# A change to a kernel

A Trainium2 kernel in Tile. Each change is traced through the code before it is run; then its result is given, and at the end why.

## The inputs

From the reference program:

~~~python
D_MODEL = 1024
BATCH = 1
SEQ = 512
DEPTH = 2
GRID_W = 64
NA_HEADS = 8
NA_HEAD_DIM = 64
NA_WIDTH = NA_HEADS * NA_HEAD_DIM
NA_ROWS = 8
NA_COLS = 16
Q_BLOCK_COLS = 16
KEY_BAND_COLS = Q_BLOCK_COLS + NA_COLS
N_COL_BLOCKS = GRID_W // Q_BLOCK_COLS
F_GROUPS = 4
F_GROUP_DIM = 128
F_WIDTH = F_GROUPS * F_GROUP_DIM
IN_COLS = 3 * NA_WIDTH + F_WIDTH + 2 * D_MODEL
D_FF = 2816
RMS_EPS = 1e-6
kernel_name = "hybrid_na_fnet_macaron_encoder"
_drawn_inputs = setup_inputs
def setup_inputs(seed: int = 0) -> dict:
    key = jax.random.key(seed)
    ks = jax.random.split(key, 20)
    L, D, F = DEPTH, D_MODEL, D_FF
    def w(k, shape, fan_in, mult=1.0):
        return jax.random.normal(k, shape, jnp.float32) * (mult * fan_in ** -0.5)
    def gain(k, shape):
        return 1.0 + 0.05 * jax.random.normal(k, shape, jnp.float32)
    return {
        "x": jax.random.normal(ks[0], (BATCH, SEQ, D), jnp.float32),
        "ffn1_norm": gain(ks[1], (L, D)),
        "ffn1_w_in": w(ks[2], (L, D, 2 * F), D),
        "ffn1_w_out": w(ks[3], (L, F, D), F),
        "mix_norm": gain(ks[4], (L, D)),
        "mix_w_in": w(ks[5], (L, D, IN_COLS), D),
        "mix_gate_bias": 0.1 * jax.random.normal(ks[6], (L, 2, D), jnp.float32),
        "na_rpb": 0.5 * jax.random.normal(ks[7], (L, NA_HEADS, 2 * NA_ROWS - 1, 2 * NA_COLS - 1), jnp.float32),
        "na_w_out": w(ks[8], (L, NA_WIDTH, D), NA_WIDTH),
        "f_w_out": w(ks[9], (L, F_WIDTH, D), F_WIDTH),
        "mix_w_o": w(ks[10], (L, D, D), D),
        "ffn2_norm": gain(ks[11], (L, D)),
        "ffn2_w_in": w(ks[12], (L, D, 2 * F), D),
        "ffn2_w_out": w(ks[13], (L, F, D), F),
        "final_norm": gain(ks[14], (D,)),
    }
def setup_inputs(seed=0):
    import zlib
    import numpy as np
    out = dict(_drawn_inputs(seed))
    spreads = {}
    factors = {'mix_gate_bias': 2.792}
    for name, (base, spread) in spreads.items():
        noise = np.random.default_rng([zlib.crc32(name.encode()), seed]).standard_normal(out[name].shape)
        drawn = base * np.exp(spread * noise) if base else spread * noise
        out[name] = __import__('jax').numpy.asarray(drawn.astype(out[name].dtype))
    for name, factor in factors.items():
        out[name] = (out[name] * factor).astype(out[name].dtype)
    return out
~~~

## The kernel

This version passes the check below. Parts that the changes do not touch are left out, as marked.

~~~python
from contextlib import ExitStack, nullcontext
import numpy as np
import concourse.bass as bass
import concourse.tile as tile
from concourse import mybir
from concourse._compat import with_exitstack
F32 = mybir.dt.float32
F32R = mybir.dt.float32r
BF16 = mybir.dt.bfloat16
I32 = mybir.dt.int32
AF = mybir.ActivationFunctionType
ALU = mybir.AluOpType
AX = mybir.AxisListType
P = 128
D = 1024
T = 512
L = 2
DT = D // P
# ... lines 19 to 21 left out
ROWS, GW, CB = 8, 64, 8
NH, DH = 8, 64
EPS = 1e-6
NEG = -1.0e30
# ... lines 26 to 37 stand in the diff
CHUNK = (((0, 1, 10), (2, 3, 4, 5), (6, 7, 8, 9)), ((11, 12, 13), (14, 15, 16, 17), (18, 19, 20, 21)))
PLACE = {f: (h, c, i) for h in range(2) for c in range(3) for i, f in enumerate(CHUNK[h][c])}
def _granules():
    names, at = [], {}
    def put(*key):
        at[key] = len(names)
# ... lines 44 to 80 left out
):
    nc = tc.nc
    V, S, G, PE = nc.vector, nc.scalar, nc.gpsimd, nc.tensor
    cp = ctx.enter_context(tc.tile_pool(name="cp", bufs=1))
    sp = ctx.enter_context(tc.tile_pool(name="sp", bufs=1))
    np_ = ctx.enter_context(tc.tile_pool(name="np", bufs=1))
    wp = ctx.enter_context(tc.tile_pool(name="wp", bufs=1))
    kp = ctx.enter_context(tc.tile_pool(name="kp", bufs=1))
    pp = ctx.enter_context(tc.tile_pool(name="pp", bufs=8, space=bass.MemoryType.PSUM))
    dp = ctx.enter_context(tc.tile_pool(name="dp", bufs=2, space=bass.MemoryType.DRAM))
    uid = [0]
    def nm(s):
        uid[0] += 1
        return f"{s}_{uid[0]}"
    def slot(dt=F32, s="k", shape=(4, 256)):
        return kp.tile([P, *shape], dt, tag="k", name=nm(s), bufs=23)
    def hilo(s):
        t = slot(F32R, s, (2, T))
        return t[:, 0, :], t[:, 1, :]
    def bank(s="ps"):
        return pp.tile([P, T], F32, tag="ps", name=nm(s))
# ... lines 102 to 107 left out
    ones = cp.tile([P, 1], F32, tag="ones", name="ones")
# ... lines 109 to 113 left out
    for _ in range(WARM):
        PE.matmul(pw, warm[:, 0:P], warm, start=True, stop=True)
    class Raw:
        def __init__(self, key, n=1024, plus=None):
            self.key, self.n, self.plus, self.t = key, n, plus, None
        def load(self, parts=1):
            if self.t is None:
                self.t = raw_pool[0](self.n)
                for c in range(0, self.n, self.n // parts):
                    cs = slice(c, c + self.n // parts)
                    nc.sync.dma_start(out=self.t[:, cs], in_=wst[GRAN_AT[self.key]][:, cs])
                if self.plus:
                    G.dma_start(out=self.t, in_=wst[GRAN_AT[self.plus]][:, 0 : self.n], accum_op=ALU.add)
    class Item:
        def __init__(self, raw, add=None, neg=False, stage=0, parts=1, pieces=1, then=None, op=ALU.add, kept=False):
# ... lines 129 to 134 left out
        def prep(self):
            n = self.raw.n
            if self.kept:
                hi, lo = slot(F32R, "whi", (1024,))[:, 0:n], slot(F32R, "wlo", (1024,))[:, 0:n]
            else:
                hi = wp.tile([P, 1024], F32R, tag="whi", name=nm("whi"), bufs=3)[:, 0:n]
                lo = wp.tile([P, 1024], F32R, tag="wlo", name=nm("wlo"), bufs=3)[:, 0:n]
            t = self.raw.t
            if self.add:
                V.tensor_tensor(t, t, self.add.t, self.op)
            if self.neg:
                S.activation(hi, t, AF.Copy, scale=-1.0)
                V.scalar_tensor_tensor(lo, t, -1.0, hi.bitcast(F32), ALU.mult, ALU.subtract)
            else:
                for c in range(0, n, n // self.parts):
                    cs = slice(c, c + n // self.parts)
                    self.last = split(hi[:, cs], lo[:, cs], t[:, cs])
            if self.then:
                G.dma_start(out=t, in_=wst[GRAN_AT[self.then]][:, 0:n], accum_op=ALU.add)
            self.out = (hi, lo)
    def stage_items():
        items, st = [], 0
        def add(*a, **k):
            items.append(Item(*a, stage=st, **k))
        def strassen(s, name, idx, sizes, order, dma=False):
            r = {}
            for q, q2 in (("a", None), ("b", None), ("c", "a"), ("d", "c")):
                r[q] = [
                    Raw((s, name(q), idx, g), n, q2 and (s, name(q2), idx, g)) for g, n in enumerate(sizes)
                ]
            d2 = [Raw((s, name("d"), idx, g), n) for g, n in enumerate(sizes)]
            for m in order:
                for g in range(len(sizes)):
                    a, b, c, d = [r[q][g] for q in "abcd"]
                    if m == 1:
                        add(a, neg=True)
                    elif m == 2:
                        add(b)
                    elif m == 3:
                        add(d, None if dma else b)
                    elif m == 4:
                        add(d2[g])
                    elif m == 5:
                        add(d, then=a.key if dma else None)
                    elif m == 6:
                        add(d, None if dma else a, then=b.key if dma else None)
                    else:
                        add(c)
        def out_sizes(c):
            return (1024, 512) if c == 0 else (1024, 1024)
        def ffn(s):
            first = not items
            for g in range(4):
                add(Raw((s, "cl", g)), parts=2 if first and g < 2 else 1, pieces=2 if first and g == 0 else 1)
            for j in range(NB):
                order = (1, 2, 5, 6, 7, 3, 4) if s == (0, 1) and j == 0 else (1, 5, 6, 2, 7, 3, 4)
                strassen(s, lambda q: q, j, (1024, 1024), order)
            for order in ((1,), (2,), (5, 6, 7, 3), (4,)):
                for c in range(3):
                    strassen(s, lambda q: "o" + q, c, out_sizes(c), order)
        for l in range(L):
            ffn((l, 1))
# ... lines 197 to 204 stand in the diff
                add(Raw((s, "um", g)), Raw((s, "un", g)), op=ALU.subtract)
            for g in range(8):
                add(Raw((s, "qk", g)))
# ... lines 208 to 218 stand in the diff
            ffn((l, 2))
        return items
    class Stream:
        def __init__(self):
            self.items = stage_items()
            self.pos = self.loaded = self.prepped = 0
            self.stage = 0
        def fetch(self, to):
            n = len(self.items)
            while self.loaded < min(to, n) and self.items[self.loaded].stage <= self.stage:
                self.items[self.loaded].load()
                self.loaded += 1
# ... lines 231 to 246 stand in the diff
    ws = Stream()
    raw_pool = [None]
    def mm3(ps, lh, ll, rh, rl, start, stop, again=False):
        PE.matmul(ps, lh, rh, start=start, stop=False, skip_group_check=again)
        PE.matmul(ps, lh, rl, start=False, stop=False, skip_group_check=again)
        PE.matmul(ps, ll, rh, start=False, stop=stop, skip_group_check=again)
    def split(hi, lo, src, scale=None):
        if scale is None:
            S.activation(hi, src, AF.Copy)
            return V.tensor_tensor(lo, src, hi.bitcast(F32), ALU.subtract)
        S.activation(hi, src, AF.Copy, scale=scale)
        return V.scalar_tensor_tensor(lo, src, scale, hi.bitcast(F32), ALU.mult, ALU.subtract)
    def small(s, n=8):
        return sp.tile([P, 8], F32, tag=s, name=nm(s), bufs=2)[:, 0:n]
# ... lines 261 to 265 left out
        for _ in range(3):
# ... lines 267 to 272 left out
    class Norm:
# ... lines 274 to 283 left out
        def squares(self, i, j, bs=(0, 1)):
            for tb in [2 * j + b for b in bs]:
                junk = sp.tile([P, T], BF16, tag="junk", name=nm("junk"), bufs=2)
                k = 4 * i + tb
                S.activation(junk, x[:, tb, i * T : (i + 1) * T], AF.Square, accum_out=self.ssq[:, k : k + 1])
# ... lines 289 to 292 left out
        def given(self, i, k, src):
# ... lines 294 to 296 left out
            for j in range(2):
                if (i, j) not in self.raw:
                    self.raw[i, j] = slot(F32, "xr")
                V.tensor_scalar(self.raw[i, j][:, k, :], src[:, j * 256 : (j + 1) * 256], g, None, ALU.mult)
        def later(self, *quads):
            self.due += quads
        def settle(self):
# ... lines 304 to 309 stand in the diff
            raw = self.raw[i, j] = slot(F32, "xr")
            for k2 in range(2):
                tr = bank("tr").rearrange("p (a b) -> p a b", a=2)
                for k in range(2):
                    d = (4 * i + 2 * k2 + k) * P
                    for b in range(2):
                        src = self.xn[2 * j + b] if self.mix else x[:, 2 * j + b, :]
                        PE.transpose(tr[:, k, b * P : (b + 1) * P], src[:, d : d + P], ident)
# ... lines 318 to 333 stand in the diff
        def inverse(self, tb):
            a, b = self.ssq[:, tb : tb + 1], self.ssq[:, 4 + tb : 5 + tb]
            e, f = small("e", 1), small("ef", 1)
            V.tensor_scalar(e, a, 1.0 / D, EPS, ALU.mult, ALU.add)
            V.tensor_scalar(f, e, -0.5, None, ALU.mult)
# ... lines 339 to 349 left out
        def roots(self, a, n):
            ms, self.r, t = small("ms", n), small("r", n), small("rt", n)
            V.tensor_tensor(ms, self.ssq[:, a : a + n], self.ssq[:, 4 + a : 4 + a + n], ALU.add)
            yield
            V.tensor_scalar(ms, ms, 1.0 / D, EPS, ALU.mult, ALU.add)
            yield
            yield from rsqrt(ms, self.r, t)
# ... lines 357 to 360 left out
    def product(ps, acts, kts, start, stop=True, again=False, hook=None, by_block=False):
        h, l, off = acts
        i = 0
        if by_block:
            w = [ws.next() for _ in range((len(kts) + 1) // 2)]
            for b in range(2):
                for i, kt in enumerate(kts):
                    c, z = slice(off + b * P, off + (b + 1) * P), slice(i % 2 * T, (i % 2 + 1) * T)
# ... lines 369 to 374 stand in the diff
            n = min(2, len(kts) - i)
            wh = wh.rearrange("p (a b) -> p a b", b=T)
            wl = wl.rearrange("p (a b) -> p a b", b=T)
            for b in range(2):
                for k in range(n):
                    c = slice(off + b * P, off + (b + 1) * P)
                    lh, ll = h[:, kts[i + k], c], l[:, kts[i + k], c]
                    mm3(
                        ps[b], lh, ll, wh[:, k, :], wl[:, k, :], start and i + k == 0,
                        stop and i + k == len(kts) - 1, again,
                    )
            if hook and i == 0:
                hook()
            i += n
    def product_T(ps, acts, start, again=False):
        h, l, off = acts
        for g in range(2):
            wh, wl = [z.rearrange("p (a b c) -> p a b c", a=2, c=P) for z in ws.next()]
            for cb in range(4):
                to = ps[cb // 2][:, cb % 2 * 256 : cb % 2 * 256 + 256]
                for k in range(2):
                    kt = 2 * g + k
                    mh, ml = h[:, kt, off : off + 256], l[:, kt, off : off + 256]
                    first = start and kt == 0
# ... lines 399 to 404 left out
    def parts(src, s):
        h, l = slot(F32R, s + "h"), slot(F32R, s + "l")
        split(h, l, src)
        return h, l, 0
# ... lines 409 to 417 left out
    def stage_ffn(norm, nxt, late):
        hx, lx = norm.h, norm.l
        at = {}
# ... lines 421 to 451 left out
        raw = norm.raw
# ... lines 453 to 458 left out
        first = norm.idx == 0
        if not first:
            norm.rstd()
        with tc.manual_schedule(engines={mybir.EngineType.DVE, mybir.EngineType.Activation}) if first else nullcontext():
# ... lines 463 to 478 left out
        acts = {
            1: (hx[0], lx[0], 0), 2: (hx[1], lx[1], 0), 3: (hx[1], lx[1], 256), 4: (hx[0], lx[0], 256),
            5: t1, 6: t2, 7: t3,
        }
# ... lines 483 to 517 left out
        def update(ps, i, j, sign, bs=(0, 1)):
            for b in bs:
                v = x[:, 2 * j + b, i * T : (i + 1) * T]
                V.scalar_tensor_tensor(v, ps[b], 0.5 * sign, v, ALU.mult, ALU.add)
# ... lines 522 to 533 left out
        made = {}
        def make(i):
            if i < len(steps) and i not in made:
                m, c, f = steps[i]
                made[i] = hl(f(), c, f"c{m}")
# ... lines 539 to 551 left out
        for jb in range(NB):
            f0 = 2 + 4 * jb
            if first and jb == 0:
                with tc.manual_schedule(engines={mybir.EngineType.DVE, mybir.EngineType.Activation}):
# ... lines 556 to 560 left out
                    s1 = snap(pa)
# ... lines 562 to 566 left out
            else:
                pa, pb, s1, sb = two(jb)
# ... lines 569 to 580 left out
            times(z2, [sb[:, 0, :], sb[:, 1, :]], 1)
            if jb == NB - 1:
                make(0)
                make(1)
# ... lines 585 to 602 stand in the diff
            )
            if i == 0:
                settle_at()
# ... lines 606 to 613 stand in the diff
            if i == 6 and not late and not nxt.mix:
                nxt.quad(0, 0)
            if m == 4 and c == 1:
                update(ps[1], 1, 0, 1)
# ... lines 618 to 641 left out
            elif late:
# ... lines 643 to 645 left out
                ):
# ... lines 647 to 672 left out
                    scaled(nxt, 0)
                    for _ in chain[1]:
                        pass
                    scaled(nxt, 1, 0)
                    whole(nxt, 1, 1)
# ... lines 678 to 685 stand in the diff
        c = slice(0, D) if i is None else slice(i * T, (i + 1) * T)
        return ob[tb][:, c], x[:, tb, c], gf[0][:, c], out[:, tb, c]
    def gained(tb, i):
        if tb not in ob:
            ob[tb] = slot(F32, "o", (D,))
        o_, v, g, _ = half(tb, i)
        V.tensor_tensor(o_, v, g, ALU.mult)
    def scaled(norm, tb, i=None):
        o_, _, _, to = half(tb, i)
        S.activation(o_, o_, AF.Copy, scale=norm.inv[tb])
        (S if i is not None else nc.sync).dma_start(out=to, in_=o_)
    def whole(norm, tb, i):
        o_, v, g, to = half(tb, i)
# ... lines 699 to 704 stand in the diff
        dfs = mp.tile([P, 2, 2, KC + HALF], F32R, tag="dft", name=nm("dft"), bufs=1)
        fc = mp.tile([P, C_N], F32R, tag="fc", name=nm("fc"), bufs=1)
        hx, lx = norm.h, norm.l
        xs = [(norm.h[i][:, k, :], norm.l[i][:, k, :]) for i in range(2) for k in range(4)]
        def wide(w):
            for k in range(2):
                c = slice(k * T, (k + 1) * T)
                yield w[0][:, c], w[1][:, c]
        def proj_T():
            ps = bank()
            wh, wl = ws.next()
            for kt in range(DT):
# ... lines 717 to 773 stand in the diff
            for g, kts in enumerate(UK):
                wh, wl = [z.rearrange("p (a b) -> p a b", b=UC) for z in ws.next()]
                for n, kt in enumerate(kts):
                    i, k = divmod(kt, 4)
                    for b in range(2):
                        c = slice(b * P, (b + 1) * P)
                        mm3(
                            ps[b][:, 0:UC], hp[i][0][:, k, c], hp[i][1][:, k, c], wh[:, n, :], wl[:, n, :],
                            kt == 0, kt == DT - 1,
# ... lines 783 to 788 stand in the diff
            V.tensor_tensor(t[32:34, 0:UC], px[0:2, 0:UC], t[0:2, 0:UC].bitcast(F32), ALU.subtract)
            ux.append(t)
            for b in range(2):
                t = slot(F32R, "ue", (2, UC))
                split(t[:, 0, :], t[:, 1, :], ps[b][:, 0:UC])
                ue.append(t)
            ps = pair("uo")
            for g in range(2):
                wh, wl = [z.rearrange("p (a b) -> p a b", b=HALF) for z in ws.next()]
                for b in range(2):
                    c = slice(b * P, (b + 1) * P)
                    for k in range(4):
                        mm3(
                            ps[b][:, 0:HALF], hm[g][0][:, k, c], hm[g][1][:, k, c], wh[:, k, :], wl[:, k, :],
                            g == 0 and k == 0, g == 1 and k == 3,
                        )
            for b in range(2):
# ... lines 806 to 812 stand in the diff
            for z in (0, *highs):
                S.activation(t[z : z + 4, 0:KC], ps[0:4, 0:KC], AF.Copy)
            V.tensor_tensor(t[lows : lows + 4, 0:KC], ps[0:4, 0:KC], t[0:4, 0:KC].bitcast(F32), ALU.subtract)
            return t
        def four_pos():
            alt = fc[0:34, C_K : C_K + KC]
            for gp in range(3):
                cs = slice(gp * P, (gp + 1) * P) if gp < 2 else slice(HALF, UC)
                ps = bank()
                to = ps[0 : cs.stop - cs.start, 0:KC]
# ... lines 823 to 831 left out
            for gp in range(2):
                cs = slice(gp * P, (gp + 1) * P)
                ps = bank()
                to = ps[:, 0:HALF]
# ... lines 836 to 840 left out
        def four_ch():
            px = bank()
            for gp in range(2):
                a = fc[:, C_ALT + 4 * gp : C_ALT + 4 * gp + 4]
                for z in range(2):
                    PE.matmul(px[0:4, 0:KC], a, ce[gp][:, z, :], start=gp == 0 and z == 0, stop=False)
            PE.matmul(px[0:4, 0:KC], fc[0:36, C_X4 : C_X4 + 4], cx[0][0:36, 0:KC], start=False, stop=True)
            p64.append(low_rows(px, "p64", 64, (32,)))
            for gp in range(2):
                ps = bank()
# ... lines 851 to 876 stand in the diff
            (qh, ql), (kh, kl) = q[hp], k[hp]
            ps = [bank(), bank()]
            for jj in range(2):
                j = 2 * pr + jj
                ks = slice(BAND[j] * 64, BAND[j] * 64 + 256)
                qs = slice(j * P, (j + 1) * P)
                for i, (a, b) in enumerate(((qh, kh), (qh, kl), (ql, kh))):
                    for e in range(2):
                        r = slice(64 * e, 64 * e + 64)
                        PE.matmul(
                            ps[e][:, jj * 256 : (jj + 1) * 256], a[r, qs], b[r, ks], start=i == 0, stop=i == 2
                        )
            s_ = [tmp(s="s"), tmp(s="s")]
# ... lines 890 to 912 stand in the diff
            for jj in range(2):
                pt = bank()
                for e in range(2):
                    for c in range(2):
                        PE.transpose(
# ... lines 918 to 920 left out
                hi, lo = hilo("p")
# ... lines 922 to 924 left out
        def att_out(i, p_):
            hp, pr = divmod(i, 2)
            po = bank()
            hs = slice(hp * P, (hp + 1) * P)
            for jj in range(2):
                ph, pl = p_[jj]
                for c in range(2):
                    vh, vl = [vch[BAND[2 * pr + jj] + 2 * c][:, z, :] for z in range(2)]
                    cs = slice(c * 256, (c + 1) * 256)
                    mm3(po[:, jj * 256 : jj * 256 + 256], vh[:, hs], vl[:, hs], ph[:, cs], pl[:, cs], c == 0, c == 1)
            oh, ol = [z.rearrange("p (r a c) -> p a r c", r=ROWS, a=4)[:, 2 * pr : 2 * pr + 2] for z in o[hp]]
# ... lines 936 to 940 left out
        def att_step(i):
            if 0 <= i - 2 < 8:
                att_out(i - 2, pt_.pop(i - 2))
            if 0 <= i - 1 < 8:
                pt_[i - 1] = att_trans(sc.pop(i - 1))
            if i < 8:
                sc[i] = att_scores(i)
        fs, ns = {}, {}
        def f_fill():
            w64 = slot(F32R, "w64", (1024,))
            G.memset(w64.bitcast(F32), 0.0)
            r64 = slot(F32, "r64", (1024,))
            nc.sync.dma_start(out=r64[0:4], in_=wst[GRAN_AT[(l, 0), "fx", 0]][0:4])
            for z in (0, 64):
# ... lines 955 to 961 stand in the diff
                    pe, po = bank(), bank()
                    for gp in range(2):
                        c = slice(gp * T + cb * P, gp * T + cb * P + P)
                        mm3(pe[:, 0:KC], eh[:, c], el[:, c], pf[gp][:, 0, :], pf[gp][:, 1, :], gp == 0, False)
                    c = slice(i * T + cb * P, i * T + cb * P + P)
# ... lines 967 to 977 left out
        def n_rows(w, cb):
            ps = bank()
            for kt, (h_, l_) in enumerate(o):
                wh, wl = w[kt // 2]
                c = slice(kt % 2 * T + cb * P, kt % 2 * T + cb * P + P)
                mm3(ps, wh[:, c], wl[:, c], h_, l_, kt == 0, kt == 3)
            return ps
        def fill_n(i, w):
            for cb in range(4):
# ... lines 987 to 993 stand in the diff
                        to[:, cb, :], src[cb // 2][:, cb % 2 * 256 : cb % 2 * 256 + 256], AF.Tanh,
                        scale=0.5, bias=gb[:, l, which, 4 * i + cb : 4 * i + cb + 1],
                    )
                return to
            def arg(src, which):
                t = src.rearrange("p a (b c) -> p (a b) c", b=2)
                return tanh(t, [src[:, 0, :], src[:, 1, :]], which)
            def gated(t, y, j):
# ... lines 1002 to 1008 stand in the diff
            def with_f(t, j):
                gated(t, fs, j)
                gf[j] = t
                both(j)
            def with_n(t, j):
                if (i, 0) in ns:
# ... lines 1015 to 1021 stand in the diff
                    s1 = snap(pa)
                elif m == 5:
                    pb = pair("B")
                    product_T(pb, acts[5], True)
                    sb = snap(pb)
                elif m == 6:
                    product_T(pa, acts[6], False, again=True)
                    s2 = snap(pa)
                elif m == 2:
# ... lines 1031 to 1037 stand in the diff
                    with_f(arg(sb, 1), 1)
                elif m == 3:
                    product_T(pb, acts[3], False, again=True)
                    less(pb, s2)
                    with_n(arg(s2, 0), 1)
                else:
                    product_T(pa, acts[4], False, again=True)
# ... lines 1045 to 1051 stand in the diff
                for j in (1, 0):
                    g = ga[j][:, cb, :]
# ... lines 1054 to 1065 stand in the diff
            for z in range(2):
                src = bass.AP(
                    tensor=vd.tensor, offset=vd.offset + (b + z) * 8 * 2 * T,
                    ap=[[GW * 2 * T, ROWS], [2 * T, 8], [1, 2 * T]],
                )
                nc.sync.dma_start(out=t[64 * z : 64 * z + 64].bitcast(F32), in_=src.bitcast(F32))
# ... lines 1072 to 1096 stand in the diff
            for z in range(2):
                V.tensor_tensor(t[z], p[z], q[z], ALU.subtract)
                yield t
            V.tensor_tensor(t[0], t[0], t[1], ALU.add)
            yield t
# ... lines 1102 to 1105 left out
        def low(h, src, s):
            l_ = slot(F32R, s + "l")
            V.tensor_tensor(l_, src, h.bitcast(F32), ALU.subtract)
            return h, l_, 0
        with tc.manual_schedule(engines={mybir.EngineType.DVE, mybir.EngineType.Activation}):
# ... lines 1111 to 1118 left out
            h2 = high(t12, "t2")
            next(third)
            acts[6] = low(h2, t12, "t2")
            t3, _ = next(third)
# ... lines 1123 to 1135 stand in the diff
        merge(1, ga1, gf1, w)
        m10, m11 = ga1
        pa = pair("wA")
        product(pa, a1, K4, True)
# ... lines 1140 to 1152 left out
        product(pa, a6, K4, False, again=True)
        put(pa, 0, 1, -1)
        a4 = combo(m10, m10, m00, ALU.subtract, "m4")
        product(pa, a7, K4, False, again=True)
# ... lines 1157 to 1159 left out
        product(pb, a3, K4, False, again=True)
        put(pb, 0, 1, 1)
        nxt.squares(0, 1)
        product(pa, a4, K4, False, again=True, hook=lambda: nxt.quad(0, 1))
        put(pa, 1, 0, 1)
        nxt.squares(1, 0)
        nxt.later((1, 1), (1, 0))
    def put(ps, i, j, sign):
# ... lines 1168 to 1173 stand in the diff
        return scope_pool[0].tile([P, 1024], F32, tag="raw", name=nm("raw"), bufs=9)[:, 0:n]
    def mix_raw(n):
        return slot(F32, "raw", (1024,))[:, 0:n]
    scope_pool = [None]
    def swap_pools(kind, fetch=True):
        if scope[0]:
            scope[0].close()
        scope[0] = ExitStack()
        name = nm("stage")
# ... lines 1183 to 1191 stand in the diff
    S.dma_start(out=gb, in_=gbias)
    V.tensor_single_scalar(gb, gb, 0.5, ALU.mult)
    swap_pools(0, False)
    norm = Norm(0)
    with tc.manual_schedule(engines={mybir.EngineType.SP}):
        for kts in ((0,), (1,), (2, 3), (4, 5), (6, 7)):
            src = slot(F32, "xt", (2, T))[:, 0 : len(kts), :]
# ... lines 1199 to 1207 left out
    for l in range(L):
        nxt = Norm(3 * l + 1)
        stage_ffn(norm, nxt, False)
        norm, nxt = nxt, Norm(3 * l + 2)
        stage_mixer(l, norm, nxt)
        norm, nxt = nxt, Norm(3 * l + 3)
        stage_ffn(norm, nxt, l == L - 1)
        norm = nxt
# ... lines 1216 to 1248 left out
        _, v, u, ga, gf = np.split(wi, [1024, 1536, 2048, 3072], axis=1)
# ... lines 1250 to 1254 left out
        first, last = ug[..., 0:64], np.zeros((DT, P, 4, 64), np.float32)
# ... lines 1256 to 1267 left out
        first, last = wf[:, 0:64], np.zeros((4, 64, D), np.float32)
# ... lines 1269 to 1291 left out
    hi = _round12(a)
# ... lines 1293 to 1299 left out
    dft = np.stack(_pair(full)).reshape(2, 2, P, KC + HALF).transpose(0, 2, 1, 3)
# ... lines 1301 to 1304 left out
    for at, f in ((C_COS, np.cos), (C_SIN, np.sin)):
# ... lines 1306 to 1309 left out
        gp, a = divmod(g, 2)
# ... lines 1311 to 1316 left out
    return np.ascontiguousarray(dft), four, np.eye(P, dtype=np.float32)
# ... lines 1318 to 1325 left out
        ws = np.clip(qc - 8, 0, 48)
# ... lines 1327 to 1344 left out
    dft, four, ident = _constants()
# ... lines 1346 to 1355 left out
~~~

## The check

Each version is built for the chip and then run in the instruction-level simulator with its race detector on. The run must end, and the outputs must be finite and agree with the reference within bounds. A version can fail by a data race, a semaphore race, a deadlock, NaN or inf, wrong values, a read of memory that it has not written, or a refusal by the build. The simulator fills memory that was never written with NaN and refuses most reads of bytes that still belong to an earlier tile. Tile gives a tile its slot at its first write; tiles of one tag take their slots in the order in which the code first writes them, while other ready work may be reordered; a deadlock over slots is found when the kernel is built.

## Change 1, to the kernel above

~~~diff
--- before.py
+++ after.py
@@ -26,12 +26,14 @@
 WARM = 9
 AHEAD = 2
 ORDER = (1, 5, 2, 6, 7, 3, 4)
-FETCH = 8
+ORDER_0 = (1, 2, 5, 6, 7, 3, 4)
+FETCH = (8, 4)
 BAND = (0, 1, 3, 4)
 HALF = T // 2
 KC = HALF + 2
 UC = HALF + 4
 UK = ((0, 1, 2), (3, 4, 5), (6, 7))
+VG = (2, 3, 0, 1)
 C_COS, C_SIN, C_ALT, C_X, C_X4, C_K = 0, 256, 512, 520, 776, 780
 C_N = C_K + KC
 NB = 5
@@ -197,8 +199,8 @@
             st += 1
             s = (l, 0)
             two = (1024, 1024)
-            for g in range(4):
-                add(Raw((s, "v", g)), kept=True)
+            for g in VG:
+                add(Raw((s, "v", g)), kept=g == VG[0])
             for g in range(3):
                 add(Raw((s, "up", g), UC * len(UK[g]), (s, "uq", g)))
             for g in range(2):
@@ -208,11 +210,12 @@
             for i in range(2):
                 add(Raw((s, "fp", i), 1024, (s, "fq", i)))
                 add(Raw((s, "fp", i)), Raw((s, "fq", i)), op=ALU.subtract)
-            st += 1
+            strassen(s, lambda q: "g" + q, 0, two, ORDER_0[0:2], True)
             for g in range(2):
                 add(Raw((s, "n", 0, g)))
-            for i in range(2):
-                strassen(s, lambda q: "g" + q, i, two, ORDER, True)
+            st += 1
+            strassen(s, lambda q: "g" + q, 0, two, ORDER_0[2:], True)
+            strassen(s, lambda q: "g" + q, 1, two, ORDER, True)
             for g in range(2):
                 add(Raw((s, "n", 1, g)))
             strassen(s, lambda q: "w" + q, 0, two, ORDER, True)
@@ -231,16 +234,16 @@
         def prep(self, to):
             n = len(self.items)
             while self.prepped < min(to, n) and self.items[self.prepped].stage <= self.stage:
-                self.fetch(self.prepped + FETCH)
+                self.fetch(self.prepped + FETCH[self.stage % 2])
                 self.items[self.prepped].prep()
                 self.prepped += 1
         def enter(self, stage):
             self.stage = stage
-            self.fetch(self.prepped + FETCH)
+            self.fetch(self.prepped + FETCH[stage % 2])
         def finish_stage(self):
             self.prep(len(self.items))
-        def next(self):
-            self.prep(self.pos + 1 + AHEAD)
+        def next(self, ahead=AHEAD):
+            self.prep(self.pos + 1 + ahead)
             it = self.items[self.pos]
             self.pos += 1
             return it.out
@@ -304,6 +307,9 @@
             while self.due:
                 self.quad(*self.due.pop(0))
         def quad(self, i, j):
+            for _ in self.quad_steps(i, j, True):
+                pass
+        def quad_steps(self, i, j, whole=False):
             self.tiles(i)
             js = slice(j * 256, (j + 1) * 256)
             hq, lq = self.h[i][:, :, js], self.l[i][:, :, js]
@@ -318,16 +324,22 @@
                 for k in range(2):
                     kt = 2 * k2 + k
                     S.activation(raw[:, kt, :], tr[:, k, :], AF.Copy, scale=self.gain(4 * i + kt))
-            split(hq, lq, raw)
-        def scale(self, j):
-            with tc.high_priority():
-                for _ in self.roots(2 * j, 2):
-                    pass
+            yield
+            if whole:
+                split(hq, lq, raw)
+                return
+            S.activation(hq, raw, AF.Copy)
+            yield
+            V.tensor_tensor(lq, raw, hq.bitcast(F32), ALU.subtract)
+        def scale(self, j, i, by_dve=False):
             for b in range(2):
-                t = self.xn[2 * j + b] = slot(F32, "xn", (D,))
-                for i in range(2):
-                    c = slice(i * T, (i + 1) * T)
-                    S.activation(t[:, c], x[:, 2 * j + b, c], AF.Copy, scale=self.r[:, b : b + 1])
+                if 2 * j + b not in self.xn:
+                    self.xn[2 * j + b] = slot(F32, "xn", (D,))
+                t, v = [z[:, i * T : (i + 1) * T] for z in (self.xn[2 * j + b], x[:, 2 * j + b, :])]
+                if by_dve:
+                    V.tensor_scalar(t, v, self.r[:, b : b + 1], None, ALU.mult)
+                else:
+                    S.activation(t, v, AF.Copy, scale=self.r[:, b : b + 1])
         def gain(self, kt):
             c = self.idx * DT + kt
             return gn[:, c : c + 1]
@@ -369,6 +381,8 @@
                     wh, wl = w[i // 2]
                     last = stop and i == len(kts) - 1
                     mm3(ps[b], h[:, kt, c], l[:, kt, c], wh[:, z], wl[:, z], start and i == 0, last, again)
+                if hook and b == 0:
+                    hook()
             return
         while i < len(kts):
             wh, wl = ws.next()
@@ -585,18 +599,46 @@
             product(pa, acts[4], K4, False, again=True)
             times(z1, pa, 0)
             late_at += [(z2, 1, f0, 4), (z1, 0, f0, 4)]
+        def last_part(i, to):
+            written.append(tc.manual_schedule(engines=WRITTEN))
+            written[-1].__enter__()
+            raw_pool[0] = mix_raw
+            ws.enter(ws.stage + 1)
+            n = [list(range(len(CHUNK[0][c]))) for c in range(3)]
+            def root():
+                make(i + 2)
+                for _ in nxt.roots(2, 2):
+                    pass
+            product(to, made.pop(i), n[0], False, False, True, hook=root)
+            def scaled_half():
+                for k in (1, 0):
+                    nxt.scale(1, k)
+            product(to, made.pop(i + 1), n[1], False, False, True, hook=scaled_half)
+            update(ps[1], 1, 0, 1)
+            nxt.quad(1, 1)
+            lower = []
+            def between():
+                lower.append(nxt.quad_steps(0, 1))
+                next(lower[0])
+            product(to, made.pop(i + 2), n[2], False, True, True, by_block=True, hook=between)
+            update(to, 1, 0, 1, (0,))
+            nxt.squares(1, 0, (0,))
+            next(lower[0])
+            update(to, 1, 0, 1, (1,))
+            nxt.squares(1, 0, (1,))
+            for _ in lower[0]:
+                pass
         ps = {}
         for i, (m, c, _) in enumerate(steps):
             make(i)
             if i:
                 make(i + 1)
+            if m == 4 and nxt.mix:
+                last_part(i, ps[7])
+                break
             key = {6: 1, 4: 7}.get(m, m)
             if key not in ps:
                 ps[key] = pair(f"o{key}")
-            if m == 4 and c == 0 and nxt.mix:
-                make(i + 2)
-                ws.finish_stage()
-                swap_pools(1)
             product(
                 ps[key], made.pop(i), list(range(len(CHUNK[0][c]))), c == 0 and m in (1, 2, 3, 5, 7), c == 2,
                 m in (4, 6), by_block=late and i == len(steps) - 1,
@@ -606,8 +648,6 @@
             if m == 4 and c == 0 and not late:
                 with tc.manual_schedule(engines={mybir.EngineType.DVE, mybir.EngineType.Activation}):
                     make(i + 2)
-                    if nxt.mix:
-                        nxt.scale(1)
                     nxt.quad(1, 1)
                     nxt.quad(0, 1)
             make(i + 2)
@@ -678,8 +718,7 @@
             else:
                 update(ps[7], 1, 0, 1)
                 nxt.squares(1, 0)
-                if not nxt.mix:
-                    nxt.later((1, 0))
+                nxt.later((1, 0))
     gf = [None]
     ob = {}
     def half(tb, i=None):
@@ -699,6 +738,7 @@
         V.scalar_tensor_tensor(o_, v, norm.inv[tb], g, ALU.mult, ALU.mult)
         nc.sync.dma_start(out=to, in_=o_)
     def stage_mixer(l, norm, nxt):
+        swap_pools(1)
         mp = mix_pool[0]
         def tmp(dt=F32, s="x"):
             return mp.tile([P, T], dt, tag="tmp", name=nm(s), bufs=8)
@@ -717,57 +757,64 @@
                 c = slice(kt * P, (kt + 1) * P)
                 mm3(ps, wh[:, c], wl[:, c], *xs[kt], kt == 0, kt == DT - 1)
             return ps
-        def parted(ps, s, order, **n):
-            hi, lo = hilo(s)
-            src = ps.rearrange(f"p (r b c) -> p {order}", r=ROWS, **n)
-            hv, lv = [z.rearrange(f"p ({order}) -> p {order}", r=ROWS, **n) for z in (hi, lo)]
-            split(hv, lv, src)
-            return hi, lo
         vd = dp.tile([T, 2, T], F32R, tag="vd", name=nm("vd"))
+        hp, hm, ex = [], [], []
         def proj_V():
             pss = {}
-            w = []
-            def some(cs, g):
+            w = {}
+            def some(cs, g, first, last):
                 for k, (wh, wl) in enumerate(wide(w[g])):
                     kt = 2 * g + k
                     for c in cs:
                         lh, ll = [z[:, c * P : (c + 1) * P] for z in xs[kt]]
-                        mm3(pss[c], lh, ll, wh, wl, kt == 0, kt == DT - 1)
+                        mm3(pss[c], lh, ll, wh, wl, first and k == 0, last and k == 1)
             def done(c):
                 t = slot(F32R, "v", (2, T))
                 split(t[:, 0, :], t[:, 1, :], pss[c])
                 nc.sync.dma_start(out=vd[c * P : (c + 1) * P].bitcast(F32), in_=t.bitcast(F32))
-            norm.scale(0)
+            ws.prep(ws.pos + 3)
+            for _ in norm.roots(0, 2):
+                pass
+            norm.scale(0, 0, True)
+            norm.scale(0, 1)
             pss[2], pss[3] = bank(), bank()
-            for g in range(4):
-                w.append(ws.next())
-                some((2, 3), g)
-                if g in (1, 2):
-                    norm.quad(g - 1, 0)
+            low = []
+            for n, g in enumerate(VG):
+                w[g] = ws.next(min(AHEAD, 3 - n))
+                some((2, 3), g, n == 0, n == 3)
+                if n >= 2:
+                    low.append(norm.quad_steps(n - 2, 0))
+                    next(low[-1])
+                    next(low[-1])
+            for z in low:
+                for _ in z:
+                    pass
+            folds = [slot(F32, "ht"), slot(F32, "ht")]
+            for i in range(2):
+                a, b, t = norm.raw[i, 0], norm.raw[i, 1], folds[i]
+                V.tensor_tensor(t[:, :, 1:HALF], a[:, :, 1:HALF], b[:, :, HALF - 1 : 0 : -1], ALU.add)
+                V.tensor_copy(t[:, :, 0:1], a[:, :, 0:1])
+                hp.append(parts(t, "hp"))
             done(2)
             done(3)
-            fold()
             pss[0], pss[1] = bank(), bank()
-            for g in range(4):
-                some((0, 1), g)
+            for n, g in enumerate(VG[::-1]):
+                some((0, 1), g, n == 0, n == 3)
+                if n == 0:
+                    for i in range(2):
+                        e = sp.tile([P, 4, 2], F32R, tag=f"ex{i}", name=nm("ex"), bufs=1)
+                        for z, src in enumerate((hx, lx)):
+                            S.activation(e[:, :, z : z + 1], src[i][:, :, HALF : HALF + 1], AF.Copy)
+                        ex.append(e)
+                if n in (0, 1):
+                    ws.prep(ws.pos + 1 + n)
+                if n > 1:
+                    a, b = norm.raw[n - 2, 0], norm.raw[n - 2, 1]
+                    V.tensor_tensor(a[:, :, 1:HALF], a[:, :, 1:HALF], b[:, :, HALF - 1 : 0 : -1], ALU.subtract)
+                    hm.append(parts(a, "hm"))
+            ws.prep(ws.pos + 3)
             done(0)
             done(1)
-        hp, hm, ex = [], [], []
-        def fold():
-            for i in range(2):
-                a, b = norm.raw[i, 0], norm.raw[i, 1]
-                e = slot(F32R, "ex", (4, 2))
-                for z, src in enumerate((hx, lx)):
-                    S.activation(e[:, :, z : z + 1], src[i][:, :, HALF : HALF + 1], AF.Copy)
-                ex.append(e)
-                t = slot(F32, "ht")
-                V.tensor_tensor(t[:, :, 1:HALF], a[:, :, 1:HALF], b[:, :, HALF - 1 : 0 : -1], ALU.add)
-                V.tensor_copy(t[:, :, 0:1], a[:, :, 0:1])
-                V.tensor_tensor(a[:, :, 1:HALF], a[:, :, 1:HALF], b[:, :, HALF - 1 : 0 : -1], ALU.subtract)
-                for src, to in ((t, hp), (a, hm)):
-                    h, l_ = slot(F32R, "hh"), slot(F32R, "hl")
-                    split(h, l_, src)
-                    to.append((h, l_))
         ue, uo, ux = [], [], []
         def proj_U():
             ps, px = pair("ue"), bank("ux")
@@ -783,6 +830,7 @@
                         )
                     PE.matmul(px[0:2, 0:UC], ex[i][:, k, :], wh[:, n, :], start=kt == 0, stop=False)
                     PE.matmul(px[0:2, 0:UC], ex[i][:, k, :], wl[:, n, :], start=False, stop=kt == DT - 1)
+            ws.prep(ws.pos + 2)
             t = tmp(F32R, s="ux")
             G.memset(t.bitcast(F32), 0.0)
             S.activation(t[0:2, 0:UC], px[0:2, 0:UC], AF.Copy)
@@ -806,7 +854,10 @@
                 t = slot(F32R, "uo", (2, HALF))
                 split(t[:, 0, :], t[:, 1, :], ps[b][:, 0:HALF])
                 uo.append(t)
-        ce, co, cx, pf, qf, p64 = [], [], [], [], [], []
+        ce, co, cx, p64 = [], [], [], []
+        pq = mp.tile([P, 2, 2, KC + HALF], F32R, tag="dft", name=nm("pq"), bufs=1)
+        pf = [pq[:, gp, :, 0:KC] for gp in range(2)]
+        qf = [pq[:, gp, :, KC:] for gp in range(2)]
         def low_rows(ps, s, lows, highs=()):
             t = tmp(F32R, s=s)
             G.memset(t.bitcast(F32), 0.0)
@@ -851,26 +902,27 @@
                 to = ps[:, 0:KC]
                 mm3(to, fc[:, C_COS : C_COS + P], fc[:, C_COS + P : C_COS + 2 * P], ce[gp][:, 0, :], ce[gp][:, 1, :], True, False)
                 PE.matmul(to, fc[0:36, C_X + gp * P : C_X + gp * P + P], cx[0][0:36, 0:KC], start=False, stop=True)
-                t = slot(F32R, "pf", (2, KC))
-                split(t[:, 0, :], t[:, 1, :], to)
-                pf.append(t)
+                split(pf[gp][:, 0, :], pf[gp][:, 1, :], to)
                 ps = bank()
                 to = ps[:, 0:HALF]
                 mm3(to, fc[:, C_SIN : C_SIN + P], fc[:, C_SIN + P : C_SIN + 2 * P], co[gp][:, 0, :], co[gp][:, 1, :], True, True)
-                t = slot(F32R, "qf", (2, HALF))
-                split(t[:, 0, :], t[:, 1, :], to)
-                qf.append(t)
+                split(qf[gp][:, 0, :], qf[gp][:, 1, :], to)
         o, q, k, bms = [], {}, {}, {}
         def proj_q(hp):
-            q[hp] = parted(proj_T(), "q", "b r c", b=4)
+            q[hp] = hilo("q")
+            hv, lv = [z.rearrange("p (j r c) -> p j r c", j=4, r=ROWS) for z in q[hp]]
+            split(hv, lv, proj_T().rearrange("p (r j c) -> p j r c", r=ROWS, j=4))
         def proj_k(hp):
-            k[hp] = parted(proj_T(), "k", "b r c", b=8)
+            k[hp] = hilo("k")
+            hv, lv = [z.rearrange("p (b r c) -> p b r c", b=8, r=ROWS) for z in k[hp]]
+            split(hv, lv, proj_T().rearrange("p (r b c) -> p b r c", r=ROWS, b=8))
             o.append(hilo("o"))
         def bias_for(hp):
             bms[hp] = []
             for e in range(2):
                 res = mp.tile([P, 3, 256], F32, tag="bm", name=nm("bm"), bufs=4)
                 nc.sync.dma_start(out=res, in_=near[l, 2 * hp + e])
+                G.tensor_single_scalar(res, res, DH**0.5, ALU.mult)
                 bms[hp].append(res)
         def att_scores(i):
             hp, pr = divmod(i, 2)
@@ -890,23 +942,23 @@
             nmx = sp.tile([P, 4], F32, tag="nmx", name=nm("nmx"), bufs=4)
             sm = sp.tile([P, 4], F32, tag="sm", name=nm("sm"), bufs=4)
             rs = sp.tile([P, 4], F32, tag="rs", name=nm("rs"), bufs=4)
-            for e in range(2):
-                near_ = bms[hp][e][:, pr : pr + 2, :].rearrange("p a b -> p (a b)")
-                V.scalar_tensor_tensor(s_[e], ps[e], DH**-0.5, near_, ALU.mult, ALU.add)
-                V.tensor_reduce(
-                    nmx[:, 2 * e : 2 * e + 2], s_[e].rearrange("p (a k) -> p a k", a=2), AX.X, ALU.max, negate=True
+            quarters = [(e, jj, slice(jj * 256, (jj + 1) * 256), 2 * e + jj) for e in range(2) for jj in range(2)]
+            for e, jj, c, z in quarters:
+                V.tensor_tensor_reduce(
+                    s_[e][:, c], ps[e][:, c], bms[hp][e][:, pr + jj, :], -(DH**-0.5), 3.0e38, ALU.add, ALU.min,
+                    nmx[:, z : z + 1],
                 )
-            for e in range(2):
-                for jj in range(2):
-                    c, z = slice(jj * 256, (jj + 1) * 256), 2 * e + jj
-                    S.activation(
-                        s_[e][:, c], s_[e][:, c], AF.Exp, bias=nmx[:, z : z + 1], accum_out=sm[:, z : z + 1]
-                    )
-                V.reciprocal(rs[:, 2 * e : 2 * e + 2], sm[:, 2 * e : 2 * e + 2])
-                se = s_[e].rearrange("p (a k) -> p a k", a=2)
-                V.tensor_tensor(
-                    se, se, rs[:, 2 * e : 2 * e + 2].unsqueeze(2).to_broadcast([P, 2, 256]), ALU.mult
+            for e, jj, c, z in quarters:
+                S.activation(
+                    s_[e][:, c], s_[e][:, c], AF.Exp, scale=-1.0, bias=nmx[:, z : z + 1], accum_out=sm[:, z : z + 1]
                 )
+                if jj:
+                    V.reciprocal(rs[:, 2 * e : 2 * e + 2], sm[:, 2 * e : 2 * e + 2])
+            se = s_[0].rearrange("p (a k) -> p a k", a=2)
+            V.tensor_tensor(se, se, rs[:, 0:2].unsqueeze(2).to_broadcast([P, 2, 256]), ALU.mult)
+            for jj in range(2):
+                c = slice(jj * 256, (jj + 1) * 256)
+                S.activation(s_[1][:, c], s_[1][:, c], AF.Copy, scale=rs[:, 2 + jj : 3 + jj])
             return s_
         def att_trans(s_):
             res = []
@@ -955,7 +1007,7 @@
                 S.activation(w64[z : z + 4], r64[0:4], AF.Copy)
             V.tensor_tensor(w64[32:36], r64[0:4], w64[0:4].bitcast(F32), ALU.subtract)
             for i in range(2):
-                (eh, el), (oh, ol) = ws.next(), ws.next()
+                (eh, el), (oh, ol) = ws.next(), ws.next(AHEAD - 1)
                 for cb in range(4):
                     if cb % 2 == 0:
                         fs[i, cb // 2] = slot(F32, "fs", (2, T))
@@ -987,7 +1039,7 @@
                 if cb % 2 == 0:
                     ns[i, cb // 2] = slot(F32, "ns", (2, T))
                 S.activation(ns[i, cb // 2][:, cb % 2, :], n_rows(w, cb), AF.Copy)
-        def gate_block(i, acts, after):
+        def gate_block(i, acts, order, after, ga, gf):
             def tanh(to, src, which):
                 for cb in range(4):
                     S.activation(
@@ -1002,7 +1054,6 @@
                 for q in range(2):
                     v = t[:, 2 * q : 2 * q + 2, :]
                     V.scalar_tensor_tensor(v, v, 1.0, y[i, q][:, :, j * 256 : (j + 1) * 256], ALU.add, ALU.mult)
-            gf, ga = [None, None], [None, None]
             def both(j):
                 if (i, 0) in ns and gf[j] is not None and ga[j] is not None:
                     V.tensor_tensor(ga[j], ga[j], gf[j], ALU.add)
@@ -1015,7 +1066,7 @@
                     gated(t, ns, j)
                 ga[j] = t
                 both(j)
-            for m in ORDER:
+            for m in order:
                 if m == 1:
                     pa = pair("A")
                     product_T(pa, acts[1], True)
@@ -1031,7 +1082,10 @@
                     pc = pair("C")
                     product_T(pc, acts[2], True)
                     less(pc, s1)
-                    with_n(arg(s1, 0), 0)
+                    t = arg(s1, 0)
+                    if i == 0:
+                        yield
+                    with_n(t, 0)
                 elif m == 7:
                     product_T(pa, acts[7], False, again=True)
                     less(pa, sb)
@@ -1045,7 +1099,7 @@
                     with_f(tanh(slot(F32, "ga"), pa, 1), 0)
                 if m in after:
                     after[m]()
-            return ga, gf
+                yield
         def merge(i, ga, gf, w):
             for cb in range(4):
                 ps = n_rows(w, cb)
@@ -1054,12 +1108,13 @@
                     V.scalar_tensor_tensor(g, g, 1.0, ps[:, j * 256 : (j + 1) * 256], ALU.add, ALU.mult)
             for j in (1, 0):
                 V.tensor_tensor(ga[j], ga[j], gf[j], ALU.add)
-        proj_V()
         for z in range(2):
             tc.keep_in_program_order(G.dma_start(out=dfs[:, z], in_=dft[z]))
         tc.keep_in_program_order(G.dma_start(out=fc, in_=four))
+        proj_V()
         bias_for(0)
         proj_U()
+        S.activation(small("rt", 1), ones, AF.Exp)
         vch = {}
         for b in range(7):
             t = vch[b] = slot(F32R, "vc", (2, T))
@@ -1072,25 +1127,38 @@
         proj_q(0)
         four_pos()
         proj_k(0)
+        proj_q(1)
+        att_step(0)
         four_ch()
-        proj_q(1)
-        for hq in range(3):
-            bias_for(hq + 1)
-            att_step(2 * hq)
-            proj_k(hq + 1)
-            att_step(2 * hq + 1)
-            if hq < 2:
-                proj_q(hq + 2)
+        bias_for(1)
+        proj_k(1)
+        att_step(1)
+        proj_q(2)
+        bias_for(2)
+        att_step(2)
+        proj_k(2)
+        att_step(3)
+        proj_q(3)
+        bias_for(3)
+        att_step(4)
+        proj_k(3)
+        att_step(5)
         f_rows = f_fill()
+        acts = {1: (hx[0], lx[0], 0), 2: (hx[1], lx[1], 0), 3: (hx[1], lx[1], 256), 4: (hx[0], lx[0], 256)}
+        ga0, gf0, ga1, gf1 = [None, None], [None, None], [None, None], [None, None]
+        block = gate_block(0, acts, ORDER_0, {6: lambda: fourth()}, ga0, gf0)
         for i, n in ((6, 3), (7, 3), (8, 2)):
             for _ in range(n):
                 next(f_rows)
+            if i == 8:
+                next(block)
             att_step(i)
         for _ in f_rows:
             pass
         swap_pools(0)
+        next(block)
         att_step(9)
-        acts = {1: (hx[0], lx[0], 0), 2: (hx[1], lx[1], 0), 3: (hx[1], lx[1], 256), 4: (hx[0], lx[0], 256)}
+        written.pop().__exit__(None, None, None)
         B = {(i, j): [z[i].bitcast(F32)[:, :, j * 256 : (j + 1) * 256] for z in (hx, lx)] for i in range(2) for j in range(2)}
         def minus(p, q, s):
             t = [slot(F32, s), slot(F32, s)]
@@ -1123,13 +1191,16 @@
             w = [ws.next(), ws.next()]
             h3 = high(t3, "t3")
             acts[7] = low(h3, t3, "t3")
-        fill_n(0, w)
         def fourth():
             V.tensor_tensor(t12, B[1, 0][0], t12, ALU.subtract)
             V.tensor_tensor(t12, t12, B[1, 0][1], ALU.add)
             split(hx[0][:, :, 256:512], lx[0][:, :, 256:512], t12)
-        m00, m01 = gate_block(0, acts, {6: fourth})[0]
-        ga1, gf1 = gate_block(1, acts, {})
+        fill_n(0, w)
+        for _ in block:
+            pass
+        m00, m01 = ga0
+        for _ in gate_block(1, acts, ORDER, {}, ga1, gf1):
+            pass
         a1 = parts(m00, "m1")
         a5 = combo(m00, m00, m01, ALU.subtract, "m5")
         w = [ws.next(), ws.next()]
@@ -1168,6 +1239,8 @@
         for b in range(2):
             v = x[:, 2 * j + b, i * T : (i + 1) * T]
             V.scalar_tensor_tensor(v, ps[b], 0.5 * sign, v, ALU.mult, ALU.add)
+    written = []
+    WRITTEN = {mybir.EngineType.DVE, mybir.EngineType.Activation, mybir.EngineType.PE}
     scope = [None]
     mix_pool = [None]
     def ffn_raw(n):
@@ -1183,9 +1256,8 @@
         scope_pool[0] = scope[0].enter_context(tc.tile_pool(name=name, bufs=1, reuse_waits="tile"))
         if kind:
             mix_pool[0] = scope_pool[0]
-            raw_pool[0] = mix_raw
-        else:
-            raw_pool[0] = ffn_raw
+            return
+        raw_pool[0] = ffn_raw
         if fetch:
             ws.enter(ws.stage + 1)
     S.dma_start(out=gn, in_=gains)
~~~

### Trace

1. Hunks in order.
- Constants: `ORDER_0`, `FETCH = (8, 4)`, `VG`.
- `stage_items`: V granules go in order 2, 3, 0, 1, only granule 2 `kept`; gate block 0 is split around `n 0`, and the stage step moves.
- Stream: `FETCH` by parity of stage, `next(ahead)`.
- Norm: `quad_steps` generator; `scale(j, i, by_dve)` on one half.
- `product`: hook inside `by_block`.
- `stage_ffn`: `last_part` replaces the three m = 4 trips and opens a written order for DVE, ACT and PE.
- Mixer: new `proj_V`, folds, `ex` in pool `sp`, `pq` in tag `dft`, rewritten softmax, new projection order, `gate_block` as a generator, `swap_pools(1)` at mixer entry.

2. Does the stream still match its consumers? The stage 1 tail is fp0, fp0−fq0, fp1, fp1−fq1, g m1 (2), g m2 (2), n0 (2). `f_fill` takes 4. The first `next(block)` runs m = 1 and takes 2. The second runs m = 2, takes 2 and stops at the inner `yield`. Then `w = [ws.next(), ws.next()]` takes n0. The remaining order is 5, 6, 7, 3, 4, as in `ORDER_0[2:]`. The eight projections run q0 k0 q1 k1 q2 k2 q3 k3, the granule order. Counts agree.

3. Does the split call break the raw updates? The second call makes fresh Raw objects. m5 loads d with c and then adds a; m6 then adds b; m3 reads the result; m4 uses `d2`. m1 and m2 only need a and b. The chain 5, 6, 3 is intact.

4. Stage parity: FFN stages are even and mixer stages odd (0, 1, 2, 3, 4), since `ffn((l, 2))` and the next `ffn((l, 1))` share a stage. In `last_part`, six FFN items remain. With `prepped = pos + 2` and eight fetched ahead, all six are already loaded through `ffn_raw`. Then `ws.enter` allows mixer raws through `mix_raw`. `swap_pools(1)` returns before a second `enter`. No stage is skipped.

5. Could the three `whi` slots lock under written order? In `by_block`, two `next()` calls prepare p, p+1, v2, v3. v2 is kept in `kp`, so `wp` holds exactly three. In `proj_V`, v3, v0, v1 fill the three; `min(AHEAD, 3 - n)` gives targets 3, 4, 4, 4, so nothing further is prepared. The second pass consumes 1, 0, 3, 2; `ws.prep(ws.pos + 1)` comes after granule 1's last matmul, the next after granule 0's. `f_fill` holds two and uses `AHEAD - 1` for the second, so again three. No slot waits on a later instruction there.

6. The n0 pair is taken inside the later DVE/ACT block with the default lookahead, so the m5 second item waits for n0's first slot, freed in `fill_n`. Does `fill_n`'s PE work wait on ACT behind that item? It needs four banks before any evacuation; `pa` holds two and `pc` at most two, leaving four. PE is no longer in written order after `written.pop()`. It can finish, so no cycle.

7. `last_part` values. `make(i + 1)` precedes the break and `root` makes i + 2. Products have start False; the last has stop True. `ps[1]` updates x(1, 0) once and `to` updates both blocks once. `roots(2, 2)` reads token blocks 2 and 3, which m = 4 does not alter. `scale(1, 1)` and `scale(1, 0)` fill both halves of xn[2], xn[3] before `quad(1, 1)` and `quad_steps(0, 1)`. The hook between blocks fires once, at b = 0, so `lower` has one entry. The `to` bank 0 is finished when read: its own group ended before block b = 1, in another bank.

8. V accumulation. First trip n = 0, g = 2, k = 0 has start; middle trip g = 0 has neither; last n = 3, g = 1, k = 1 has stop. Reversed: start at g = 1, stop at g = 2. `xs[2 * g + k]` matches the granule. Columns 256 to 511 come from quads (1,1), (0,1); columns 0 to 255 are written by the two `low` generators, exhausted before the second pass. `roots(0, 2)` comes after `squares(1, 0, …)`.

9. Folding: `t` covers 1 to 255 plus column 0 before `parts(t)`. `a` is overwritten only in the later loop, after both sums. Extra tuple element 0 in `hp`, `hm` is harmless, since use is by index 0 and 1. `ex` reads column 256, written by the j = 1 quads.

10. `kp` slots (23; `hilo` is one slot). At the second V pass: xr 4, v2 2, hp 4, v 2, raws 5, hm0 2 = 19. At `f_fill` near `att_step(7)`: vch 7, q and k 2, o 3, p 2, w64 1, fs 3, raws 3 = 21. At `att_step(8)`: vch 7, o 4, p 2, fs 4, s1 1, raws 2 = 20, with w64 finished. The total in `last_part` rests partly on left-out lines and cannot be formed. This is tight, but the printed phases fit.

11. `pq` shares tag `dft` with one buffer, same shape [P,2,2,KC+HALF]. Its first write is in `four_ch`, after `four_pos`. The exact reads of `dfs` are left out, but they belong to the position transform producing `ce`, `co`. `pf` is KC wide and `qf` HALF, disjoint. The last readers are in `f_fill`, exhausted before `swap_pools(0)`.

12. Softmax: (qk + 8·near)·(−1/8) = −(qk/8 + near). The min over it is −max. `exp(-s + nmx)` is exp(score − max). Masked: −8e30 becomes +1e30, then exp(−1e30) = 0; 3e38 is finite and above it. Every 256-column quarter has its own `nmx` and `sm` column, z = 2e + jj. Head 1 is scaled by rs columns 2, 3. The DVE operation has one PSUM input, within the limit of one that the Trainium skill's PSUM page states. GpSimd scales `res` in SBUF only.

13. `bm` has four buffers. `bias_for(2)` follows `att_step(1)`, the last scores of pair 0; `bias_for(3)` follows `att_step(3)`. `tmp` has eight: two scores sets, cx and p64 stay under it. Both fit in written order.

14. Gate block: `acts` is one dict, so `acts[5]` to `acts[7]` set later are seen. `fourth` is reached through a lambda after its definition and rewrites hx[0] columns 256 on, before m = 4 only. `fill_n(0, w)` stands before `for _ in block`, so the delayed `with_n(t, 0)` meets filled `ns`. `pa` keeps its two banks meanwhile; `att_step(8)` needs three more at most. Block 1 gets no pause.

15. Weighing: indices, accumulation flags and lookahead counts all close. The riskiest new access is the written PE/ACT/DVE order over three `whi` slots, closed by the counts of step 5, with `kept=g == VG[0]`, `ws.next(min(AHEAD, 3 - n))` and, in `f_fill`, `ws.next(AHEAD - 1)`. What remains is a slot cycle in the unprinted FFN tail, which no printed line shows. The forecast is a pass.

Verdict before the run: it passes the check (chance of passing: 77 in 100).

### Result

The version passed the check. It also gave the right result on a Trainium2 chip.

## Why change 1 passed

A near version deadlocked:

~~~text
DeadlockException: Deadlock detected!
Tile whi_771_4068 (needed by I-4071, InstActivation from kernel.py::258) is waiting for a slot of tag 'whi' of pool 'wp' (bufs=3); all of that tag's slots are held by whi_731_3851, whi_750_3956, whi_768_4062.
Tile ps_787_4160 (needed by I-4161, InstMatmult from kernel.py::969) is waiting for a slot of tag 'ps' of pool 'pp' (bufs=8); all of that tag's slots are held by ps_774_4074, ps_775_4075, ps_777_4094, ps_778_4095, ps_781_4115, ps_782_4116, ps_784_4135, ps_785_4152.
If the tiles on a line above must be live at the same time, raise bufs= for their tag or give some of them another tag.
  line 1423, in kernel: with tile.TileContext(nc) as tc:
~~~

From that version to this one:

~~~diff
--- before.py
+++ after.py
@@ -1008,5 +1008,5 @@
             V.tensor_tensor(w64[32:36], r64[0:4], w64[0:4].bitcast(F32), ALU.subtract)
             for i in range(2):
-                (eh, el), (oh, ol) = ws.next(), ws.next()
+                (eh, el), (oh, ol) = ws.next(), ws.next(AHEAD - 1)
                 for cb in range(4):
                     if cb % 2 == 0:
~~~

`f_fill` could most easily have broken. DVE, ACT and PE follow written order until `written.pop()`, and `wp` has three `whi` slots.

In the near version, the second plain `ws.next()` prepares to p + 4, so items p, p+1, p+2 hold the slots and item p+3 needs a fourth. Its ACT write, `whi_771_4068` in I-4071, stands before every copy out of the new PSUM banks. Item p's slot is freed only after trip cb = 3.

By `((6, 3), (7, 3), (8, 2))`, three trips run before `att_step(6)`. They take six banks. `att_out` takes one and the first `pt = bank()` one: the eight holders named. The second `pt`, likely `ps_787_4160`, waits; PE cannot reach cb = 3, and ACT cannot empty a bank.

`ws.next(AHEAD - 1)` prepares to p + 3, already reached by the first call, so nothing is added. The rule comes from the code and the message: in written order, a slot-taking write must not precede the evacuations that the slot's last reader depends on. The count of three slots is also kept by `kept=g == VG[0]` and `min(AHEAD, 3 - n)`; versions without these are not run.

The trace in hindsight. Step 5 decided it: "uses `AHEAD - 1` for the second, so again three" is the count that the near version breaks. It did not follow PE through `att_step(6)`, where the eighth bank goes.

Recounted: targets 3, 4, 4, 4; slot sums 19, 21 and 20; four free banks in step 6; softmax 8e30 / 8 = 1e30.

Step 10 assumed the raw counts, since the load code of `Item` is left out, and could not total `last_part`. Step 11 took the reads of `dfs` from left-out lines. The passing build settles the slot-cycle doubts of steps 6, 10 and 15 for this version; the chip run confirms its values.

To carry over. When a change puts PE, ACT and DVE in written order around a look-ahead stream, count the slots each `next()` prepares while earlier items are still unread, and walk PE to the last reader, counting banks that only later ACT copies can free.
